# A change to a kernel

A Trainium2 kernel in Tile. Each change is traced through the code before it is run; then its result is given, and at the end why.

## The inputs

From the reference program:

~~~python
D_MODEL = 1024
BATCH = 1
SEQ = 256
DEPTH = 2
GRID_W = 64
CTX_LEN = 256
N_MIXERS = 3
N_POOL_LAYERS = len(range(0, DEPTH, N_MIXERS))
N_DIFF_LAYERS = len(range(1, DEPTH, N_MIXERS))
N_NAT_LAYERS = len(range(2, DEPTH, N_MIXERS))
D_FF = ((8 * D_MODEL // 3 + 255) // 256) * 256
N_MOD = 9
POOL_WINDOWS = (2, 4, 8, 16)
POOL_GROUPS = len(POOL_WINDOWS)
POOL_GW = D_MODEL // POOL_GROUPS
DIFF_HEADS = 8
DIFF_HD = D_MODEL // DIFF_HEADS // 2
NAT_HEADS = 16
NAT_HD = D_MODEL // NAT_HEADS
NAT_WIN_ROWS = 8
NAT_WIN_COLS = 16
ROPE_THETA = 10000.0
Q_BLOCK = 128
NORM_EPS = 1e-6
HEAD_DIM = 64
N_A_LAYERS = DEPTH // 2
N_B_LAYERS = DEPTH - N_A_LAYERS
MEM_LEN = 256
MEM_HEADS = 4
MEM_W = MEM_HEADS * HEAD_DIM
RWKV_HEADS = (D_MODEL - MEM_W) // HEAD_DIM
RWKV_W = RWKV_HEADS * HEAD_DIM
DECAY_LORA = 64
AAA_LORA = 64
GATE_LORA = 128
RWKV_SHIFT_W = 3 * RWKV_W + DECAY_LORA + AAA_LORA + GATE_LORA
A_IN_W = RWKV_SHIFT_W + MEM_W
DIL_GROUP_HEADS = 4
BLOCK = 128
def setup_inputs(seed=0):
    out = dict(first_inputs(seed))
    for name, value in second_inputs(seed + 1).items():
        if name != "x":
            out[name + "_2"] = value
    return out
def setup_inputs(seed=0):
    import zlib
    import numpy as np
    out = dict(_drawn_inputs(seed))
    spreads = {}
    factors = {'ffn_pre_norm_2': 4.526,
     'mix_norm_2': 3.098,
     'ffn_post_norm_2': 5.571,
     'mem_norm_2': 8.0,
     'mem_q_norm_2': 8.0,
     'mem_k_norm_2': 8.0,
     'a_w_up_2': 4.593,
     'a_a0_2': 3.288,
     'a_kk_scale_2': 51.008,
     'a_k_a_2': 5.88,
     'a_lnx_g_2': 26.386,
     'a_lnx_b_2': 53.551,
     'b_q_norm_2': 8.0,
     'kv_norm_2': 8.0,
     'kv_k_norm_2': 8.0,
     'rel_bias_2': 12.093}
    for name, (base, spread) in spreads.items():
        noise = np.random.default_rng([zlib.crc32(name.encode()), seed]).standard_normal(out[name].shape)
        drawn = base * np.exp(spread * noise) if base else spread * noise
        out[name] = __import__('jax').numpy.asarray(drawn.astype(out[name].dtype))
    for name, factor in factors.items():
        out[name] = (out[name] * factor).astype(out[name].dtype)
    return out
~~~

## The kernel

This version passes the check below. Parts that the changes do not touch are left out, as marked.

~~~python
import math
from contextlib import ExitStack
import concourse.bass as bass
import concourse.tile as tile
from concourse import mybir
from concourse._compat import with_exitstack
F32 = mybir.dt.float32
F32R = mybir.dt.float32r
I32 = mybir.dt.int32
AF = mybir.ActivationFunctionType
ALU = mybir.AluOpType
AX = mybir.AxisListType
PSUM = bass.MemoryType.PSUM
DRAM = bass.MemoryType.DRAM
D = 1024
NC = 8
T = 256
# ... lines 18 to 24 left out
NCONST = sum(w for _, w in CONSTS)
MAGIC = 0x5F3759DF
# ... lines 27 to 48 stand in the diff
        nc.sync.dma_start(out=t, in_=self.a["consts"])
# ... lines 50 to 52 left out
            o += w
# ... lines 54 to 60 stand in the diff
        return self.msp.tile([128, 512], F32, tag="ms", name=name)
    def sm(self, shape, name="sm", tag=None):
        return self.smp.tile(shape, F32, tag=tag or name, name=name)
    def wblk(self, src, n):
        nc = self.nc
        raw = self.rawp.tile([128, 2048], F32, tag="raw", name="raw")
        nc.sync.dma_start(out=raw[:, :n], in_=src)
        hi = self.whp.tile([128, 2048], F32R, tag="hi", name="whi")
        lo = self.wlp.tile([128, 2048], F32R, tag="lo", name="wlo")
        h = n // 2
        for s in (slice(0, h), slice(h, n)):
            nc.scalar.copy(out=hi[:, s], in_=raw[:, s])
            nc.vector.tensor_sub(lo[:, s], raw[:, s], hi[:, s].bitcast(F32))
# ... lines 74 to 79 left out
    def split(self, hi, lo, x):
        self.nc.scalar.copy(out=hi, in_=x)
        self.nc.vector.tensor_sub(lo, x, hi.bitcast(F32))
    def scaled_split(self, hi, lo, x, col):
        self.nc.scalar.mul(out=hi, in_=x, mul=col)
        self.nc.vector.scalar_tensor_tensor(out=lo, in0=x, scalar=col, in1=hi.bitcast(F32), op0=ALU.mult, op1=ALU.subtract)
    def rsqrt(self, out, v, n):
# ... lines 87 to 92 left out
        for i in range(3):
            o = out if i == 2 else y
# ... lines 95 to 110 stand in the diff
            nc.tensor.matmul(ps[:, t:t + 1], lhsT=acc[:, t * 128:(t + 1) * 128], rhs=self.ones[:, 0:1], start=True, stop=True)
        v = self.sm([128, 2], "st_v")
        nc.vector.tensor_scalar(out=v, in0=ps[:, 0:2], scalar1=1.0 / D, scalar2=EPS, op0=ALU.mult, op1=ALU.add)
        r = self.sm([128, 2], "st_r")
        self.rsqrt(r, v, 2)
        if not bc:
            return r, None
        dg = self.page(name="dg", n=256)
        for t in range(2):
            nc.vector.tensor_scalar(out=dg[:, t * 128:(t + 1) * 128], in0=self.ident, scalar1=r[:, t:t + 1], scalar2=None, op0=ALU.mult)
        pb = self.ms("rbp")
        nc.tensor.matmul(pb[:, 0:T], lhsT=self.ones, rhs=dg, start=True, stop=True)
# ... lines 123 to 134 stand in the diff
    def swiglu_in(self, w, j, k0, xh, xl, gh, gl, sl):
        nc = self.nc
        n = sl.stop - sl.start
        wh, wl = w
        pg, pu = self.mm("pg_"), self.mm("pu_")
        for g, ps in ((0, pg), (1, pu)):
            for k in range(NC):
                c = slice(k * 256 + g * 128, k * 256 + g * 128 + 128)
                self.mac3(ps[:, :n], wh[:, c], wl[:, c], xh[k][:, sl], xl[k][:, sl], k == 0, k == NC - 1)
        sg = self.page(name="sg")
        nc.scalar.activation(out=sg[:, :n], in_=pg[:, :n], func=AF.Silu)
        nc.vector.tensor_tensor(out=sg[:, :n], in0=sg[:, :n], in1=pu[:, :n], op=ALU.mult)
        nc.scalar.copy(out=gh[:, sl], in_=sg[:, :n])
        nc.vector.tensor_sub(gl[:, sl], sg[:, :n], gh[:, sl].bitcast(F32))
    def ffn_first(self, s, x, w_in, w_out, gm, streams, post, lead=3, tail=3, fill=()):
        nc = self.nc
        norm, xh, xl = x
        full = slice(0, T * len(streams))
        parts = [slice(c, c + T) for c in streams]
        for half in range(2):
            g = {}
            def w1(j):
                g[j] = self.page(F32R, "gh"), self.page(F32R, "gl")
                return self.wblk(w_in[half * HALF + j], 2048)
            j0 = 0
            if half == 0 and len(parts) > 1:
                ws = []
                for i, sl in enumerate(parts):
                    norm(i)
                    for j in range(lead):
                        if i == 0:
                            ws.append(w1(j))
                        self.swiglu_in(ws[j], j, 0, xh, xl, *g[j], sl)
                j0 = lead
# ... lines 169 to 177 stand in the diff
            def p2(d, w, sl):
                n = sl.stop - sl.start
                ps = self.mm("py")
                for k in range(HALF):
                    c = slice(k * 128, k * 128 + 128)
                    self.mac3(ps[:, :n], w[0][:, c], w[1][:, c], g[k][0][:, sl], g[k][1][:, sl], k == 0, k == HALF - 1)
# ... lines 184 to 192 stand in the diff
                for i, sl in enumerate(parts):
                    for d in range(cut, NC):
                        p2(d, ws[d - cut], sl)
                    post(i)
            elif half == 1:
                post(0)
    def ada_setup(self):
# ... lines 200 to 202 left out
        self.sc = self.cst.tile([128, NC, 32], F32, name="sc")
        nc.vector.memset(self.sc, 0.0)
        nc.scalar.activation(out=self.sc[:, :, 0:2], in_=cc, func=AF.Silu)
        self.mod = [self.cst.tile([128, 72, 2], F32, name=f"mod{l}") for l in range(2)]
    def ada_steps(self, l, r):
# ... lines 208 to 210 left out
        def step(k):
            if k == 0:
                box["ps"] = self.mm("adp")
            raw = self.rawp.tile([128, 2048], F32, tag="raw", name="raw")
            nc.sync.dma_start(out=raw[:, :ng * 512], in_=a["ada_w"][l, k * 128:(k + 1) * 128, r * 2048:r * 2048 + ng * 512])
            for j in range(ng):
                nc.tensor.matmul(box["ps"][32 * j:32 * j + 32, :], lhsT=self.sc[:, k, :], rhs=raw[:, j * 512:(j + 1) * 512],
                                 start=k == 0, stop=k == NC - 1, tile_position=(0, 32 * j))
            if k == NC - 1:
# ... lines 220 to 226 stand in the diff
                nc.vector.tensor_tensor(
                    out=self.mod[l][:, r * 16:r * 16 + ng * 4, :].rearrange("p (j q) s -> p j q s", q=4),
                    in0=pt[:, 0:4 * m].rearrange("p (q j t) -> p j q t", q=4, t=32)[:, :, :, 0:2],
                    in1=b.rearrange("p (j q o) -> p j q o", q=4, o=1).to_broadcast([128, ng, 4, 2]), op=ALU.add)
        return [lambda k=k: step(k) for k in range(NC)]
    def vec(self, name, i=0, n=1):
        o = VEC[name] + i
        return self.vecs[:, o:o + n]
# ... lines 235 to 237 left out
    def scale_cols(self, l, n, m, name):
        t = self.cst.tile([128, NC, 2], F32, name=name)
        g = self.vec("norm_g", (l * 3 + n) * 8, 8).rearrange("p (k o) -> p k o", o=1)
        self.nc.vector.scalar_tensor_tensor(out=t, in0=self.mod[l][:, m * 8:m * 8 + 8, :], scalar=1.0,
                                            in1=g.to_broadcast([128, NC, 2]), op0=ALU.add, op1=ALU.mult)
        return lambda k, i: t[:, k, i:i + 1]
    def gate_cols(self, l, m, name):
        t = self.cst.tile([128, NC, 2], F32, name=name)
        self.nc.vector.tensor_scalar(out=t, in0=self.mod[l][:, m * 8:m * 8 + 8, :], scalar1=0.5, scalar2=None, op0=ALU.mult)
# ... lines 247 to 253 stand in the diff
            p = self.page(name="pp", n=272)
# ... lines 255 to 261 stand in the diff
                o = self.page(name="pw", n=272)
                lo, hi = 8 - w // 2, 264 + w // 2 - 2 * half
                if 2 * half == w:
                    nc.vector.tensor_add(o[:, 8:264], cur[:, 8 - half:264 - half], cur[:, 8:264])
                else:
                    nc.vector.tensor_add(o[:, lo:hi], cur[:, lo:hi], cur[:, lo + half:hi + half])
                cur, half = o, 2 * half
# ... lines 269 to 273 left out
            self.split(*par[k], dd)
        for d in range(NC):
            g, e = d // 2, d % 2
            ps = self.mm("pps")
# ... lines 278 to 284 stand in the diff
        lam = self.sm([64, 2], "lam")
        dl = self.vec("diff_lam", 0, 4)
        for i in range(2):
            nc.vector.tensor_tensor(out=lam[:, i:i + 1], in0=dl[0:64, 2 * i:2 * i + 1], in1=dl[0:64, 2 * i + 1:2 * i + 2], op=ALU.mult)
        pl = self.ms("lamp")
# ... lines 290 to 292 left out
        nlam = self.cst.tile([128, 1], F32, name="nlam")
        nc.vector.tensor_sub(nlam, le[:, 1:2], le[:, 0:1])
        nc.vector.tensor_scalar(out=nlam, in0=nlam, scalar1=-LI, scalar2=None, op0=ALU.add)
        subg = self.cst.tile([128, 1], F32, name="subg")
        nc.vector.tensor_scalar(out=subg, in0=self.vec("diff_subln_g"), scalar1=1.0 - LI, scalar2=None, op0=ALU.mult)
# ... lines 298 to 304 stand in the diff
            nc.vector.tensor_tensor(out=x, in0=x, in1=self.cos, op=ALU.mult)
            nc.vector.tensor_add(out, x, t)
        def fm(ps, w, e, sl):
            for k in range(NC):
                c = slice(k * 256 + e * 128, k * 256 + e * 128 + 128)
                self.mac3(ps, w[0][:, c], w[1][:, c], xh[k][:, sl], xl[k][:, sl], k == 0, k == NC - 1)
        def tm(ps, w, t):
            for k in range(NC):
                c = slice(k * 256, k * 256 + 256)
                sl = slice(t * 128, t * 128 + 128)
                self.mac3(ps, xh[k][:, sl], xl[k][:, sl], w[0][:, c], w[1][:, c], k == 0, k == NC - 1)
        oh = [self.page(F32R, "oh") for _ in range(NC)]
        for b in range(4):
# ... lines 318 to 338 left out
            for e in range(2):
                ps = self.mm("pk")
                fm(ps[:, :T], wk, e, slice(T, 2 * T))
# ... lines 342 to 346 left out
            po = self.ms("po")
            l = self.sm([128, 4, 2], "al")
            for e in range(2):
                for t in range(2):
                    n = e * 2 + t
# ... lines 352 to 358 stand in the diff
                        nm = self.sm([128, 1], "anm")
# ... lines 360 to 363 left out
                    c = self.sm([128, 1], "ac")
# ... lines 365 to 371 stand in the diff
                    nc.scalar.copy(out=at, in_=pt)
# ... lines 373 to 384 left out
            nc.vector.tensor_scalar(out=f, in0=f, scalar1=1.0 / 128, scalar2=EPS, op0=ALU.mult, op1=ALU.add)
            self.rsqrt(f, f, 4)
            nc.vector.tensor_tensor(out=f, in0=f, in1=r0, op=ALU.mult)
# ... lines 388 to 394 stand in the diff
                o = oh[2 * b + e]
                self.scaled_split(o[:, 0:T], o[:, T:2 * T], pt[:, e * 256:e * 256 + 256], subg)
        for b in range(4):
            w = self.wblk(wo[b], 2048)
            for e in range(2):
                d = 2 * b + e
                ps = self.mm("pwo")
# ... lines 402 to 408 stand in the diff
            for f in steps:
                f()
        w_in = lambda l, n: a["ffn_w_in"][l * 2 + n]
        w_out = lambda l, n: a["ffn_w_out"][l * 2 + n]
# ... lines 413 to 429 stand in the diff
            self.ffn_first(s, (mod_norm(l, 0, 0, x, f"A{l}0"), *x), w_in(l, 0), w_out(l, 0), (l, 2), (0, T), post, fill=fill)
            run(fill)
            if l == 0:
# ... lines 433 to 436 left out
                A = self.scale_cols(0, 1, 4, "A01")
                co = self.cst.tile([128, NC, 2], F32, name="pco")
                nc.vector.tensor_tensor(out=co, in0=self.mod[0][:, 40:48, :],
                                        in1=self.vec("pool_scale", 0, 8).rearrange("p (k o) -> p k o", o=1).to_broadcast([128, NC, 2]), op=ALU.mult)
                def mix(i):
                    self.pool_stream(s, i, st[i][1], A, self.mcol(0, 3), lambda k, i: co[:, k, i:i + 1])
# ... lines 443 to 448 left out
                self.ffn_first(s, (norm, *x), w_in(0, 1), w_out(0, 1), (0, 8), (0, T), post, fill=nxt)
                run(nxt)
            else:
# ... lines 452 to 455 left out
                post(0)
# ... lines 457 to 469 stand in the diff
        for k in range(n):
            c = slice(k * wc + e * 128, k * wc + e * 128 + 128)
            self.mac3(ps, w[0][:, c], w[1][:, c], *x[k], k == 0, k == n - 1)
    def tm(self, ps, w, t, x):
        for k in range(NC):
            c = slice(k * 256, k * 256 + 256)
            xt = [q[:, t * 128:t * 128 + 128] for q in x[k]]
            self.mac3(ps, *xt, w[0][:, c], w[1][:, c], k == 0, k == NC - 1)
# ... lines 478 to 498 stand in the diff
                w = self.wblk(w_out[half * NC + d], HALF * 128)
# ... lines 500 to 506 stand in the diff
        for b in range(2 * nb):
# ... lines 508 to 518 left out
            nc.scalar.square(out=sq, in_=o)
            ss = self.sm([128, 8], "kss")
            nc.vector.reduce_sum(ss, sq.rearrange("p (h d) -> p h d", d=64), axis=AX.X)
            nc.vector.tensor_scalar(out=ss, in0=ss, scalar1=1.0 / 64, scalar2=EPS, op0=ALU.mult, op1=ALU.add)
# ... lines 523 to 529 stand in the diff
            kt = self.page(name="kvt")
            nc.scalar.copy(out=kt, in_=pt)
            ks.append(kt)
        return ks, vs
    def query(self, ps, gain, ss, i):
        nc = self.nc
        q = self.page(name="qz", n=256)
        nc.scalar.mul(out=q, in_=ps, mul=gain)
        sq = self.page(name="qs", n=256)
        nc.scalar.square(out=sq, in_=ps)
# ... lines 540 to 542 left out
    def query_scale(self, ss, r, n, name):
# ... lines 544 to 549 left out
        nc.vector.tensor_scalar(out=v, in0=v, scalar1=EPS, scalar2=None, op0=ALU.add)
# ... lines 551 to 555 left out
    def attend_out(self, po, l, out):
        nc = self.nc
        rl = self.sm([128, 8], "rl")
        nc.vector.reciprocal(rl, l)
# ... lines 560 to 566 stand in the diff
        for e in range(2):
            self.split(*out[e], pt[:, e * T:e * T + T])
    def mem_attention(self, q, sc, kv, out):
        nc = self.nc
        kt, v = kv[0][0], kv[1][0]
        po = self.ms("mpo")
# ... lines 573 to 579 stand in the diff
            nc.vector.reduce_max(mx, ps.rearrange("p (t k) -> p t k", t=2), axis=AX.X)
            nc.vector.scalar_tensor_tensor(out=mx, in0=mx, scalar=-1.0, in1=sc[:, :, h], op0=ALU.mult, op1=ALU.mult)
# ... lines 582 to 588 stand in the diff
            et = self.page(name="met")
            nc.scalar.copy(out=et, in_=pt)
# ... lines 591 to 595 left out
    def project_out(self, s, w, y, n):
        nc = self.nc
        for b in range(4):
            wb = self.wblk(w[b], n * 256)
            for e in range(2):
# ... lines 601 to 611 stand in the diff
        for i in range(3):
# ... lines 613 to 635 left out
        for q in range(3):
# ... lines 637 to 639 left out
            raw = {}
# ... lines 641 to 646 left out
        gain = self.query_gain("mem_q_norm", "mem_k_norm", 0)
        qz = [self.query(project(20 + e, wq)[:, :T], gain, sq3, e) for e in range(2)]
        sc = self.query_scale(sq3, r, 4, "mq")
        self.mem_attention(qz, sc, kv, y[6:8])
    def rwkv_pairs(self, q, raw, wa, gl, up, y):
        nc = self.nc
        mm = nc.tensor.matmul
# ... lines 654 to 669 left out
        pt = self.ms("rnt")
        for t in range(2):
            nc.tensor.transpose(pt[0:4, t * 128:t * 128 + 128], rn[:, t * 4:t * 4 + 4], self.ident)
        rt = self.page(name="rnr", n=256)
        nc.scalar.copy(out=rt[0:4, :], in_=pt[0:4, 0:T])
        AR, MN, NV, TQ, TOK, GB = {}, {}, {}, {}, {}, {}
        pc = self.sm([128, 2, 4], "pc")
# ... lines 677 to 683 stand in the diff
            for i, nm in ((0, 0), (1, 6)):
                nc.scalar.activation(out=sg[:, i * T:i * T + T], in_=pz[i][:, 0:T], func=AF.Exp, scale=-1.0, bias=self.nwa[:, nm + c:nm + c + 1])
            nc.vector.tensor_scalar(out=sg, in0=sg, scalar1=1.0, scalar2=None, op0=ALU.add)
            nc.vector.reciprocal(sg, sg)
            aa = sg[:, T:2 * T]
            cs = self.page(name="cs", n=256)
            nc.vector.tensor_tensor_scan(cs, self.smask, sg[:, 0:T], 0.0, ALU.mult, ALU.add)
# ... lines 691 to 696 left out
            pb = self.ms("rnb")
# ... lines 698 to 705 left out
            nc.vector.tensor_scalar(out=aa, in0=aa, scalar1=-1.0, scalar2=self.vec("a_k_a", c), op0=ALU.add, op1=ALU.mult)
            nc.vector.scalar_tensor_tensor(out=k0, in0=aa, scalar=1.0, in1=k0, op0=ALU.add, op1=ALU.mult)
# ... lines 708 to 720 stand in the diff
                        for h in H:
                            mm(p4[h, x, n, :], lhsT=lt(h, n), rhs=rh(h, n), start=True, stop=True)
                return ps, p4
            A = lambda h, n: ar[h, 0, n, :]
            R = lambda h, n: ar[h, 1, n, :]
            B = lambda h, n: bk[h, 0, n, :]
            K = lambda h, n: bk[h, 1, n, :]
            I = lambda h, n: self.ident[h, h]
            V = lambda h, n: v0[h, n * 64:n * 64 + 64]
            px, _ = grid((B, A), (A, B))
# ... lines 731 to 742 left out
            pm, _ = grid((K, A), (B, R))
            MN[e] = self.page(name="mn")
            o0, i1 = m8(MN[e], self.gmask, 2)
            i0, _ = m8(pm, self.gmask, 2)
            nc.vector.tensor_tensor(out=o0, in0=i0, in1=i1, op=ALU.mult)
            pn, _ = grid((K, R), (V, I))
            NV[e] = self.page(name="nv")
            nc.vector.tensor_tensor(out=v4(NV[e][:, 0:T]), in0=v4(pn[:, 0:T]), in1=self.gmask[:, 64:128].rearrange("p (o i) -> p o i", o=1).to_broadcast([128, 4, 64]), op=ALU.mult)
            nc.scalar.copy(out=NV[e][:, T:2 * T], in_=pn[:, T:2 * T])
            pk, _ = grid((B, I), (K, I))
# ... lines 753 to 755 left out
            NV[e] = NV[e].rearrange("p (x n i) -> p x n i", x=2, n=4)
# ... lines 757 to 763 stand in the diff
                z = self.page(name="z", n=256)
                nc.scalar.copy(out=z, in_=pz[:, 0:T])
                T_, Q_ = (lambda h, n: t4[h, 0, n, :]), (lambda h, n: t4[h, 1, n, :])
                Z_ = lambda h, n: v4(z)[h, n, :]
                w = T if lv == 5 else 2 * T
                pd, _ = grid((Q_, Z_), (Z_, Q_)) if lv < 5 else grid((Q_, Z_))
                nt = self.page(name="tq")
                nc.vector.tensor_tensor(out=nt[:, 0:w], in0=pd[:, 0:w], in1=tq[:, 0:w], op=ALU.add)
# ... lines 772 to 774 left out
        st = None
        for n in range(4):
            pw = self.ms("pw")
            p3 = pw[:, 0:128].rearrange("p (e i) -> p e i", e=2)
            for e in range(2):
                for h in H:
                    if st is not None:
                        mm(p3[h, e, :], lhsT=AR[e][h, 0, n, :], rhs=st[h, e, :], start=True, stop=False)
                    mm(p3[h, e, :], lhsT=MN[e][h, 0, n, :], rhs=NV[e][h, 1, n, :], start=st is None, stop=True)
            w = self.sm([128, 2, 64], "rw")
            nc.vector.tensor_copy(w, p3)
            pu = self.ms("pu")
            u3 = pu[:, 0:128].rearrange("p (e i) -> p e i", e=2)
            for e in range(2):
                for h in H:
                    mm(u3[h, e, :], lhsT=TQ[e][h, n, :], rhs=w[h, e, :], start=True, stop=True)
# ... lines 791 to 797 stand in the diff
                        mm(n3[h, e, :], lhsT=TOK[e][h, 0, n, :], rhs=u[h, e, :], start=True, stop=False)
                        mm(n3[h, e, :], lhsT=TOK[e][h, 1, n, :], rhs=NV[e][h, 1, n, :], start=False, stop=True)
                ns = self.sm([128, 2, 64], "rs")
# ... lines 801 to 807 stand in the diff
                    if st is not None:
                        mm(y3[h, e, :], lhsT=AR[e][h, 1, n, :], rhs=st[h, e, :], start=True, stop=False)
                    mm(y3[h, e, :], lhsT=MN[e][h, 1, n, :], rhs=u[h, e, :], start=st is None, stop=False)
                    mm(y3[h, e, :], lhsT=NV[e][h, 0, n, :], rhs=NV[e][h, 1, n, :], start=False, stop=True)
            nc.scalar.copy(out=yt[:, n], in_=y3)
            st = ns
# ... lines 814 to 817 left out
        bc = lambda t: t.rearrange("p (g o) -> p g o", o=1).to_broadcast([128, 8, 64])
        nc.vector.tensor_tensor(out=y8, in0=y8, in1=bc(mean), op=ALU.subtract)
        sq = self.page(name="ysq").rearrange("p (g i) -> p g i", g=8)
        nc.scalar.square(out=sq, in_=y8)
        var = self.sm([128, 8], "yvr")
        nc.vector.reduce_sum(var, sq, axis=AX.X)
# ... lines 824 to 830 stand in the diff
                    mm(pf[h, e * T + n * 64:e * T + n * 64 + 64], lhsT=yt[h, n, e, :], rhs=self.ident[h, h], start=True, stop=True)
        for e in range(2):
            c = 2 * q + e
            o = self.page(name="yo", n=256)
            nc.scalar.activation(out=o, in_=pf[:, e * T:e * T + T], func=AF.Identity, scale=self.vec("a_lnx_g", c), bias=self.vec("a_lnx_b", c))
            nc.vector.tensor_tensor(out=o, in0=o, in1=GB[e][:, T:2 * T], op=ALU.add)
            nc.vector.tensor_tensor(out=o, in0=o, in1=GB[e][:, 0:T], op=ALU.mult)
            self.split(*y[c], o)
    def memory_kv(self, l):
        nc = self.nc
        ms = [self.page(name="mem") for _ in range(4)]
        for i in range(4):
# ... lines 843 to 849 stand in the diff
        self.nc.vector.tensor_tensor(out=g, in0=self.vec(q, l), in1=self.vec(k, l), op=ALU.mult)
# ... lines 851 to 857 stand in the diff
# ... lines 858 to 863 left out
# ... lines 864 to 870 stand in the diff
        self.skew = self.drp.tile([12, 128, L], F32, name="skew")
        nc.sync.dma_start(out=self.skew, in_=ok[0:12, 0:L].rearrange("p (o l) -> p o l", o=1).to_broadcast([12, 128, L]))
# ... lines 873 to 879 stand in the diff
# ... lines 880 to 888 left out
        sc = self.query_scale(s3, r, 16, "dq")
        po = self.ms("dpo")
        l = self.sm([128, 8], "dl")
        flat = self.skew.rearrange("h c l -> (h c l)")
        for hh in range(4):
            bt = [self.page(name="bt", n=256) for _ in range(3)]
# ... lines 895 to 899 left out
            for t in range(2):
                n = 128 * (t + 1)
                ex = [self.page(name="dx", n=256) for _ in range(3)]
# ... lines 903 to 909 stand in the diff
# ... lines 910 to 916 left out
# ... lines 917 to 923 stand in the diff
                    nc.scalar.copy(out=et[:, 0:384], in_=pt[:, 0:384])
# ... lines 925 to 927 left out
        self.mem_attention(q[6:8], sc[:, :, 12:16], mkv, y[2:4])
    def second_block(self, s):
        a = self.a
        def parts(n):
            p = [self.page(F32R, "ym") for _ in range(n)]
            return [(t[:, 0:T], t[:, T:2 * T]) for t in p]
        g = lambda n, l: lambda k: self.vec(n, l * 8 + k)
# ... lines 935 to 949 left out
VECS = [("norm_g", 48), ("ada_b", 144), ("pool_scale", 8), ("final_g", 8), ("diff_subln_g", 1), ("diff_lam", 4),
# ... lines 951 to 958 left out
def model_kernel(ctx, tc, a, out):
    nc = tc.nc
# ... lines 961 to 975 stand in the diff
# ... lines 976 to 1050 left out
        lo, hi = np.clip(t - w // 2, 0, 255), np.clip(t - w // 2 + w - 1, 0, 255)
# ... lines 1052 to 1075 left out
~~~

## The check

Each version is built for the chip and then run in the instruction-level simulator with its race detector on. The run must end, and the outputs must be finite and agree with the reference within bounds. A version can fail by a data race, a semaphore race, a deadlock, NaN or inf, wrong values, a read of memory that it has not written, or a refusal by the build. The simulator fills memory that was never written with NaN and refuses most reads of bytes that still belong to an earlier tile. Tile gives a tile its slot at its first write; tiles of one tag take their slots in the order in which the code first writes them, while other ready work may be reordered; a deadlock over slots is found when the kernel is built. The race detector takes semaphore waits and drains, with what follows from them, as order. Queue order serves between TensorE's matmuls and transposes, except in the row-tile case below; on another engine it does not order a compute instruction's write after an earlier compute instruction's read, whatever the distance. It also counts as data races, when nothing orders them, two engines on one PSUM bank and 32-partition quadrant, reads included; two matmuls from different row tiles of one tiling mode into one bank and quadrant; and two Pool instructions in which different Q7 cores both read or both write the same 16 partitions, the cores being counted from each operand's start partition. A wait on an engine's compute instruction covers its earlier compute instructions. Most reads of SBUF or PSUM bytes last written under another tensor's name are refused, padding included.

## Change 1, to the kernel above

~~~diff
--- before.py
+++ after.py
@@ -27,22 +27,27 @@
 class Core:
     def __init__(self, ctx, tc, a):
         self.tc, self.nc, self.a = tc, tc.nc, a
-        p = lambda **k: ctx.enter_context(tc.tile_pool(**k))
-        self.cst = p(name="cst", bufs=1)
-        self.res = p(name="res", bufs=1)
-        self.rawp = p(name="rawp", bufs=2)
-        self.whp = p(name="whp", bufs=4)
-        self.wlp = p(name="wlp", bufs=4)
-        self.pgp = p(name="pgp", bufs=44)
-        self.smp = p(name="smp", bufs=3)
-        self.mmp = p(name="mmp", bufs=6, space=PSUM)
-        self.msp = p(name="msp", bufs=2, space=PSUM)
+        self.ctx, self.scope = ctx, None
+        self.cst = self.pool("cst", 1)
+        self.res = self.pool("res", 1)
+        self.smp = self.pool("smp", 2)
+        self.mmp = self.pool("mmp", 3, space=PSUM)
+        self.msp = self.pool("msp", 5, space=PSUM)
+        self.drp = self.pool("drp", 1, space=DRAM)
         nc = self.nc
         self.ones = self.cst.tile([128, 128], F32, name="ones")
         nc.vector.memset(self.ones, 1.0)
-        self.drp = p(name="drp", bufs=1, space=DRAM)
         self.magic = self.cst.tile([128, 1], I32, name="magic")
         nc.vector.memset(self.magic, MAGIC)
+    def pool(self, name, bufs, ctx=None, **k):
+        return (ctx or self.ctx).enter_context(self.tc.tile_pool(name=name, bufs=bufs, **k))
+    def stage(self, name, raw, w, full, half):
+        if self.scope is not None:
+            self.scope.close()
+        self.scope = ExitStack()
+        p = lambda n, b: self.pool(n + name, b, self.scope)
+        self.rawp, self.whp, self.wlp = p("rawp", raw), p("whp", w), p("wlp", w)
+        self.pgp, self.hpp = p("pgp", full), p("hpp", half)
     def load_consts(self):
         nc = self.nc
         t = self.cst.tile([128, NCONST], F32, name="consts")
@@ -54,7 +59,9 @@
         self.vecs = self.cst.tile([128, NV], F32, name="vecs")
         nc.sync.dma_start(out=self.vecs, in_=self.a["vecs"])
     def page(self, dt=F32, name="pg", n=512):
-        return self.pgp.tile([128, n], dt, tag="pg", name=name)
+        if n > 272:
+            return self.pgp.tile([128, n], dt, tag="pg", name=name)
+        return self.hpp.tile([128, n], dt, tag="hp", name=name)
     def mm(self, name="mm"):
         return self.mmp.tile([128, 512], F32, tag="mm", name=name)
     def ms(self, name="ms"):
@@ -95,16 +102,15 @@
             nc.vector.scalar_tensor_tensor(out=u, in0=y, scalar=-0.5, in1=y, op0=ALU.mult, op1=ALU.mult)
             nc.vector.tensor_tensor(out=u, in0=u, in1=v, op=ALU.mult)
             nc.vector.scalar_tensor_tensor(out=o, in0=u, scalar=1.5, in1=y, op0=ALU.add, op1=ALU.mult)
-    def stats(self, chunks, c0, name, bc=True):
+    def stats(self, x, bc=True):
         nc = self.nc
         acc = self.page(name="acc", n=256)
         for k in range(NC):
-            x = chunks[k][:, c0:c0 + T]
             if k == 0:
-                nc.scalar.square(out=acc, in_=x)
+                nc.scalar.square(out=acc, in_=x[k])
             else:
                 q = self.page(name="sq", n=256)
-                nc.scalar.square(out=q, in_=x)
+                nc.scalar.square(out=q, in_=x[k])
                 nc.vector.tensor_add(acc, acc, q)
         ps = self.ms("ssp")
         for t in range(2):
@@ -123,12 +129,12 @@
         rb = self.page(name="rb", n=256)
         nc.scalar.copy(out=rb, in_=pb[:, 0:T])
         return r, rb
-    def modulate(self, chunks, c0, rb, A, B, xh, xl):
+    def modulate(self, s, i, rb, A, B, xh, xl):
         nc = self.nc
         for k in range(NC):
-            sl = slice(c0, c0 + T)
+            sl = slice(i * T, i * T + T)
             h = self.page(name="h", n=256)
-            nc.vector.tensor_tensor(out=h, in0=chunks[k][:, sl], in1=rb, op=ALU.mult)
+            nc.vector.tensor_tensor(out=h, in0=s[k][i], in1=rb, op=ALU.mult)
             nc.vector.tensor_scalar(out=h, in0=h, scalar1=A(k), scalar2=B(k), op0=ALU.mult, op1=ALU.add)
             nc.scalar.copy(out=xh[k][:, sl], in_=h)
             nc.vector.tensor_sub(xl[k][:, sl], h, xh[k][:, sl].bitcast(F32))
@@ -169,9 +175,8 @@
             elif half == 0:
                 norm(0)
             for j in range(j0, HALF):
-                for _ in range(3):
-                    if fill:
-                        fill.pop(0)()
+                if fill:
+                    fill.pop(0)()
                 self.swiglu_in(w1(j), j, 0, xh, xl, *g[j], full)
             if half == 0:
                 gate = self.gate_cols(*gm, f"gate{gm[0]}{gm[1]}")
@@ -184,9 +189,11 @@
                 for i, q in enumerate(parts):
                     if q.start >= sl.start and q.stop <= sl.stop:
                         o = slice(q.start - sl.start, q.stop - sl.start)
-                        nc.vector.scalar_tensor_tensor(out=s[d][:, q], in0=ps[:, o], scalar=gate(d, i), in1=s[d][:, q], op0=ALU.mult, op1=ALU.add)
+                        nc.vector.scalar_tensor_tensor(out=s[d][i], in0=ps[:, o], scalar=gate(d, i), in1=s[d][i], op0=ALU.mult, op1=ALU.add)
             cut = NC - tail if half == 1 and len(parts) > 1 else NC
             for d in range(cut):
+                if fill:
+                    fill.pop(0)()
                 p2(d, self.wblk(w_out[half * NC + d], HALF * 128), full)
             if cut < NC:
                 ws = [self.wblk(w_out[half * NC + d], HALF * 128) for d in range(cut, NC)]
@@ -220,7 +227,7 @@
                 m = 32 * ng
                 row = self.page(name="adr")
                 nc.scalar.copy(out=row[:m, :], in_=box["ps"][:m, :])
-                pt = self.mm("adt")
+                pt = self.ms("adt")
                 for q in range(4):
                     nc.tensor.transpose(pt[:, q * m:(q + 1) * m], row[:m, q * 128:(q + 1) * 128], self.ident[:m, :m])
                 b = self.vec("ada_b", l * 72 + r * 16, ng * 4)
@@ -247,7 +254,6 @@
         return lambda k, i: t[:, k, i:i + 1]
     def pool_stream(self, s, i, rb, A, B, coef):
         nc = self.nc
-        c0 = i * T
         par = {}
         for k in range(NC):
             w = 2 << (k // 2)
@@ -255,7 +261,7 @@
             nc.gpsimd.memset(p[:, 0:8], 0.0)
             nc.gpsimd.memset(p[:, 264:272], 0.0)
             h = p[:, 8:264]
-            nc.vector.tensor_tensor(out=h, in0=s[k][:, c0:c0 + T], in1=rb, op=ALU.mult)
+            nc.vector.tensor_tensor(out=h, in0=s[k][i], in1=rb, op=ALU.mult)
             nc.vector.tensor_scalar(out=h, in0=h, scalar1=A(k, i), scalar2=B(k, i), op0=ALU.mult, op1=ALU.add)
             cur, half = p, 1
             while half < w:
@@ -278,7 +284,7 @@
             for q in range(2):
                 c = slice((g * 2 + q) * 256 + e * 128, (g * 2 + q) * 256 + e * 128 + 128)
                 self.mac3(ps[:, :T], self.pw[0][:, c], self.pw[1][:, c], *par[g * 2 + q], q == 0, q == 1)
-            nc.vector.scalar_tensor_tensor(out=s[d][:, c0:c0 + T], in0=ps[:, :T], scalar=coef(d, i), in1=s[d][:, c0:c0 + T], op0=ALU.mult, op1=ALU.add)
+            nc.vector.scalar_tensor_tensor(out=s[d][i], in0=ps[:, :T], scalar=coef(d, i), in1=s[d][i], op0=ALU.mult, op1=ALU.add)
     def diff_attention(self, s, xh, xl, norm1, wqkv, wo, gate):
         nc = self.nc
         LI = LAM_INIT
@@ -298,7 +304,7 @@
         def rope(out, ps):
             x = self.page(name="rx", n=256)
             nc.scalar.copy(out=x, in_=ps)
-            pr = self.mm("prot")
+            pr = self.ms("prot")
             nc.tensor.matmul(pr[:, :T], lhsT=self.perm, rhs=x, start=True, stop=True)
             t = self.page(name="rt", n=256)
             nc.vector.tensor_tensor(out=t, in0=pr[:, :T], in1=self.sin, op=ALU.mult)
@@ -352,7 +358,7 @@
                     mx = self.sm([128, 2], "amx")
                     ex = []
                     for j in range(2):
-                        ps = self.mm("psc")
+                        ps = self.ms("psc")
                         pr = slice(64 * j, 64 * j + 64)
                         nc.tensor.matmul(ps, lhsT=q[e][pr, t * 128:t * 128 + 128], rhs=kt[e][pr, :], start=True, stop=True)
                         nc.vector.reduce_max(mx[:, j:j + 1], ps, axis=AX.X)
@@ -365,7 +371,7 @@
                     nc.vector.reciprocal(c, l[:, n, 1:2])
                     nc.vector.scalar_tensor_tensor(out=c, in0=l[:, n, 0:1], scalar=c, in1=nlam, op0=ALU.mult, op1=ALU.mult)
                     nc.vector.scalar_tensor_tensor(out=ex[0], in0=ex[1], scalar=c, in1=ex[0], op0=ALU.mult, op1=ALU.add)
-                    pt = self.mm("pat")
+                    pt = self.ms("pat")
                     for m in range(4):
                         nc.tensor.transpose(pt[:, m * 128:m * 128 + 128], ex[0][:, m * 128:m * 128 + 128], self.ident)
                     at = self.page(name="at")
@@ -388,7 +394,7 @@
             on = self.page(name="on")
             for n in range(4):
                 nc.vector.tensor_scalar(out=on[:, n * 128:n * 128 + 128], in0=po[:, n * 128:n * 128 + 128], scalar1=f[:, n:n + 1], scalar2=None, op0=ALU.mult)
-            pt = self.mm("pot")
+            pt = self.ms("pot")
             for n in range(4):
                 nc.tensor.transpose(pt[:, n * 128:n * 128 + 128], on[:, n * 128:n * 128 + 128], self.ident)
             for e in range(2):
@@ -402,7 +408,7 @@
                 for k in range(NC):
                     c = slice(k * 256 + e * 128, k * 256 + e * 128 + 128)
                     self.mac3(ps[:, :T], w[0][:, c], w[1][:, c], oh[k][:, 0:T], oh[k][:, T:2 * T], k == 0, k == NC - 1)
-                nc.vector.scalar_tensor_tensor(out=s[d][:, 0:T], in0=ps[:, :T], scalar=gate(d, 0), in1=s[d][:, 0:T], op0=ALU.mult, op1=ALU.add)
+                nc.vector.scalar_tensor_tensor(out=s[d][0], in0=ps[:, :T], scalar=gate(d, 0), in1=s[d][0], op0=ALU.mult, op1=ALU.add)
     def first_block(self, s):
         nc, a = self.nc, self.a
         def run(steps):
@@ -413,17 +419,17 @@
         st = {}
         run(self.ada_steps(0, 0))
         for i in range(2):
-            st[i] = self.stats(s, i * T, "st")
+            st[i] = self.stats([t[i] for t in s])
         rest = [f for r in range(1, 5) for f in self.ada_steps(0, r)]
         nxt = [f for r in range(5) for f in self.ada_steps(1, r)]
         def mod_norm(l, n, m, x, name):
             A = self.scale_cols(l, n, m + 1, name)
             B = self.mcol(l, m)
-            return lambda i: self.modulate(s, i * T, st[i][1], lambda k: A(k, i), lambda k: B(k, i), *x)
+            return lambda i: self.modulate(s, i, st[i][1], lambda k: A(k, i), lambda k: B(k, i), *x)
         def parts():
             return [self.page(F32R, "xh") for _ in range(NC)], [self.page(F32R, "xl") for _ in range(NC)]
         def post(i):
-            st[i] = self.stats(s, i * T, "st")
+            st[i] = self.stats([t[i] for t in s])
         for l in range(2):
             fill = rest if l == 0 else []
             x = parts()
@@ -457,13 +463,13 @@
                 x = parts()
                 self.ffn_first(s, (mod_norm(1, 2, 6, x, "A12"), *x), w_in(1, 1), w_out(1, 1), (1, 8), (0,), post)
         for k in range(NC):
-            nc.vector.tensor_tensor(out=s[k][:, 0:T], in0=s[k][:, 0:T], in1=st[0][1], op=ALU.mult)
-            nc.vector.tensor_scalar(out=s[k][:, 0:T], in0=s[k][:, 0:T], scalar1=self.vec("final_g", k), scalar2=None, op0=ALU.mult)
+            nc.vector.tensor_tensor(out=s[k][0], in0=s[k][0], in1=st[0][1], op=ALU.mult)
+            nc.vector.tensor_scalar(out=s[k][0], in0=s[k][0], scalar1=self.vec("final_g", k), scalar2=None, op0=ALU.mult)
     def gained(self, s, gain):
         out = []
         for k in range(NC):
             p = self.page(F32R, "xg")
-            self.scaled_split(p[:, 0:T], p[:, T:2 * T], s[k][:, 0:T], gain(k))
+            self.scaled_split(p[:, 0:T], p[:, T:2 * T], s[k], gain(k))
             out.append((p[:, 0:T], p[:, T:2 * T]))
         return out
     def fm(self, ps, w, e, x, n=NC, wc=256):
@@ -478,21 +484,21 @@
     def ffn_second(self, s, gain, w_in, w_out, before=None):
         nc = self.nc
         x = self.gained(s, gain)
-        rb = self.stats(s, 0, "st2")[1]
+        rb = self.stats(s)[1]
         g = []
         for j in range(2 * HALF):
             w = self.wblk(w_in[j], 2048)
             pg, pu = self.mm("pg_"), self.mm("pu_")
             self.fm(pg[:, :T], w, 0, x)
             self.fm(pu[:, :T], w, 1, x)
-            m = self.page(name="sg")
-            nc.vector.tensor_tensor(out=m[:, 0:T], in0=pg[:, :T], in1=rb, op=ALU.mult)
-            nc.scalar.activation(out=m[:, 0:T], in_=m[:, 0:T], func=AF.Silu)
-            nc.vector.tensor_tensor(out=m[:, T:2 * T], in0=pu[:, :T], in1=rb, op=ALU.mult)
-            nc.vector.tensor_tensor(out=m[:, 0:T], in0=m[:, 0:T], in1=m[:, T:2 * T], op=ALU.mult)
+            m, mu = self.page(name="sg", n=256), self.page(name="su", n=256)
+            nc.vector.tensor_tensor(out=m, in0=pg[:, :T], in1=rb, op=ALU.mult)
+            nc.scalar.activation(out=m, in_=m, func=AF.Silu)
+            nc.vector.tensor_tensor(out=mu, in0=pu[:, :T], in1=rb, op=ALU.mult)
+            nc.vector.tensor_tensor(out=m, in0=m, in1=mu, op=ALU.mult)
             p = self.page(F32R, "g2")
             g.append((p[:, 0:T], p[:, T:2 * T]))
-            self.split(*g[j], m[:, 0:T])
+            self.split(*g[j], m)
         for d in range(NC):
             ps = self.mm("py")
             for half in range(2):
@@ -500,7 +506,7 @@
                 for k in range(HALF):
                     c = slice(k * 128, k * 128 + 128)
                     self.mac3(ps[:, :T], w[0][:, c], w[1][:, c], *g[half * HALF + k], half == 0 and k == 0, half == 1 and k == HALF - 1)
-            nc.vector.scalar_tensor_tensor(out=s[d][:, 0:T], in0=ps[:, :T], scalar=0.5, in1=s[d][:, 0:T], op0=ALU.mult, op1=ALU.add)
+            nc.vector.scalar_tensor_tensor(out=s[d], in0=ps[:, :T], scalar=0.5, in1=s[d], op0=ALU.mult, op1=ALU.add)
     def head_kv(self, x, r, w, nb):
         nc = self.nc
         ks, vs = [], []
@@ -523,7 +529,7 @@
             self.rsqrt(ss, ss, 8)
             nc.vector.tensor_tensor(out=o.rearrange("p (h d) -> p h d", d=64), in0=o.rearrange("p (h d) -> p h d", d=64),
                                     in1=ss.rearrange("p (h o) -> p h o", o=1).to_broadcast([128, 8, 64]), op=ALU.mult)
-            pt = self.mm("pkt")
+            pt = self.ms("pkt")
             for e in range(2):
                 for t in range(2):
                     nc.tensor.transpose(pt[:, e * T + t * 128:e * T + t * 128 + 128], o[:, t * T + e * 128:t * T + e * 128 + 128], self.ident)
@@ -560,7 +566,7 @@
         o = self.page(name="ao")
         nc.vector.tensor_tensor(out=o.rearrange("p (h d) -> p h d", d=64), in0=po.rearrange("p (h d) -> p h d", d=64),
                                 in1=rl.rearrange("p (h o) -> p h o", o=1).to_broadcast([128, 8, 64]), op=ALU.mult)
-        pt = self.mm("aot")
+        pt = self.ms("aot")
         for e in range(2):
             for t in range(2):
                 nc.tensor.transpose(pt[:, e * T + t * 128:e * T + t * 128 + 128], o[:, t * T + e * 128:t * T + e * 128 + 128], self.ident)
@@ -573,7 +579,7 @@
         l = self.sm([128, 8], "ml")
         for h in range(4):
             pr = slice(64 * (h % 2), 64 * (h % 2) + 64)
-            ps = self.mm("mps")
+            ps = self.ms("mps")
             for t in range(2):
                 nc.tensor.matmul(ps[:, t * T:t * T + T], lhsT=q[h // 2][pr, t * 128:t * 128 + 128], rhs=kt[pr, (h // 2) * T:(h // 2) * T + T], start=True, stop=True)
             mx = self.sm([128, 2], "mmx")
@@ -582,7 +588,7 @@
             ex = self.page(name="mex")
             for t in range(2):
                 nc.scalar.activation(out=ex[:, t * T:t * T + T], in_=ps[:, t * T:t * T + T], func=AF.Exp, bias=mx[:, t:t + 1], scale=sc[:, t, h:h + 1], accum_out=l[:, t * 4 + h:t * 4 + h + 1])
-            pt = self.mm("mpt")
+            pt = self.ms("mpt")
             for m in range(2):
                 for t in range(2):
                     nc.tensor.transpose(pt[:, m * T + t * 128:m * T + t * 128 + 128], ex[:, t * T + m * 128:t * T + m * 128 + 128], self.ident)
@@ -601,11 +607,11 @@
                 ps = self.mm("pwo")
                 self.fm(ps[:, :T], wb, e, y, n)
                 d = 2 * b + e
-                nc.vector.tensor_tensor(out=s[d][:, 0:T], in0=ps[:, :T], in1=s[d][:, 0:T], op=ALU.add)
+                nc.vector.tensor_tensor(out=s[d], in0=ps[:, :T], in1=s[d], op=ALU.add)
     def rwkv_mix(self, s, y):
         nc, a = self.nc, self.a
         x = self.gained(s, lambda k: self.vec("mix_norm", k))
-        r, rb = self.stats(s, 0, "stm")
+        r, rb = self.stats(s)
         self.nwa = self.sm([128, 12], "nwa")
         nc.vector.tensor_scalar(out=self.nwa, in0=self.vec("a_w0", 0, 12), scalar1=-1.0, scalar2=None, op0=ALU.mult)
         lora = [self.page(name="lora") for _ in range(3)]
@@ -677,7 +683,7 @@
         for e in range(2):
             c = 2 * q + e
             k0, r0, v0 = raw[c]
-            pz = [self.mm("pz") for _ in range(2)]
+            pz = [self.ms("pz") for _ in range(2)]
             for i in range(2):
                 mm(pz[i][:, 0:T], lhsT=up(c)[H[i], :], rhs=wa[H[i], :], start=True, stop=True)
             sg = self.page(name="sgm")
@@ -708,13 +714,13 @@
             nc.vector.tensor_tensor(out=bk[:, 1], in0=v4(k0), in1=v4(pinv), op=ALU.mult)
             nc.vector.scalar_tensor_tensor(out=k0, in0=r0, scalar=self.vec("a_r_k", c), in1=k0, op0=ALU.mult, op1=ALU.mult)
             GB[e] = self.page(name="gb")
-            pg = self.mm("pgb")
+            pg = self.ms("pgb")
             mm(pg[:, 0:T], lhsT=up(6 + c), rhs=gl, start=True, stop=True)
             mm(pg[:, T:2 * T], lhsT=self.blk, rhs=k0, start=True, stop=True)
             nc.scalar.copy(out=GB[e][:, 0:T], in_=pg[:, 0:T])
             nc.vector.tensor_tensor(out=GB[e][:, T:2 * T], in0=pg[:, T:2 * T], in1=v0, op=ALU.mult)
             def grid(*terms):
-                ps = self.mm("pgr")
+                ps = self.ms("pgr")
                 p4 = ps.rearrange("p (x n i) -> p x n i", x=2, n=4)
                 for x, (lt, rh) in enumerate(terms):
                     for n in range(4):
@@ -757,7 +763,7 @@
             TOK[e] = TOK[e].rearrange("p (x n i) -> p x n i", x=2, n=4)
             for lv in range(1, 6):
                 t4 = tq.rearrange("p (x n i) -> p x n i", x=2, n=4)
-                pz = self.mm("pzl")
+                pz = self.ms("pzl")
                 for n in range(4):
                     for h in H:
                         mm(v4(pz[:, 0:T])[h, n, :], lhsT=v4(nb[lv])[h, n, :], rhs=t4[h, 0, n, :], start=True, stop=True)
@@ -791,7 +797,7 @@
             u = self.sm([128, 2, 64], "ru")
             nc.vector.tensor_copy(u, u3)
             if n < 3:
-                pn = self.mm("psn")
+                pn = self.ms("psn")
                 n3 = pn[:, 0:128].rearrange("p (e i) -> p e i", e=2)
                 for e in range(2):
                     for h in H:
@@ -801,7 +807,7 @@
                 if st is not None:
                     nc.vector.tensor_tensor(out=ns, in0=n3, in1=st, op=ALU.add)
                 nc.vector.tensor_tensor(out=ns, in0=n3 if st is None else ns, in1=pc[:, :, n:n + 1].to_broadcast([128, 2, 64]), op=ALU.mult)
-            py = self.mm("pyy")
+            py = self.ms("pyy")
             y3 = py[:, 0:128].rearrange("p (e i) -> p e i", e=2)
             for e in range(2):
                 for h in H:
@@ -824,7 +830,7 @@
         nc.vector.tensor_scalar(out=var, in0=var, scalar1=1.0 / 64, scalar2=LNX_EPS, op0=ALU.mult, op1=ALU.add)
         self.rsqrt(var, var, 8)
         nc.vector.tensor_tensor(out=y8, in0=y8, in1=bc(var), op=ALU.mult)
-        pf = self.mm("pyf")
+        pf = self.ms("pyf")
         for e in range(2):
             for n in range(4):
                 for h in H:
@@ -843,7 +849,7 @@
             nc.sync.dma_start(out=ms[i], in_=self.a["mem"][:, 2 * i:2 * i + 2, :])
         mk = [ms[k // 2][:, (k % 2) * T:(k % 2) * T + T] for k in range(NC)]
         x = self.gained(mk, lambda k: self.vec("mem_norm", l * 8 + k))
-        r, _ = self.stats(mk, 0, "stk", bc=False)
+        r, _ = self.stats(mk, bc=False)
         return self.head_kv(x, r, self.a["mem_w_kv"][l], 1)
     def query_gain(self, q, k, l):
         g = self.sm([128, 1], "qg")
@@ -851,7 +857,7 @@
         return g
     def shared_kv(self, s):
         x = self.gained(s, lambda k: self.vec("kv_norm", k))
-        r, _ = self.stats(s, 0, "stv", bc=False)
+        r, _ = self.stats(s, bc=False)
         return self.head_kv(x, r, self.a["kv_w"], 3)
     def bias_setup(self):
         nc, a = self.nc, self.a
@@ -864,7 +870,7 @@
         nc.sync.dma_start(out=rel, in_=a["rel_bias"])
         nc.sync.dma_start(out=ok[0:12, 0:L], in_=a["okm"])
         nc.sync.dma_start(out=ng[0:12, 0:L], in_=a["ngm"])
-        ps = self.mm("pbias")
+        ps = self.ms("pbias")
         nc.tensor.matmul(ps[0:12, 0:384], lhsT=rel, rhs=oh[0:32, 0:384], start=True, stop=True)
         nc.vector.tensor_tensor(out=ok[0:12, 0:L], in0=ps[0:12, 0:L], in1=ok[0:12, 0:L], op=ALU.mult)
         nc.vector.tensor_tensor(out=ok[0:12, 0:L], in0=ok[0:12, 0:L], in1=ng[0:12, 0:L], op=ALU.add)
@@ -873,7 +879,7 @@
     def dil_mix(self, s, kv, y):
         nc, a = self.nc, self.a
         x = self.gained(s, lambda k: self.vec("mix_norm", 8 + k))
-        r, _ = self.stats(s, 0, "std", bc=False)
+        r, _ = self.stats(s, bc=False)
         mkv = self.memory_kv(1)
         ssq = self.ms("ssd")
         s3 = ssq[:, 0:32].rearrange("p (t n) -> p t n", t=2)
@@ -903,7 +909,7 @@
                 mx = self.sm([128, 3], "dmx")
                 for g in range(3):
                     c, pr = g * 2 + hh // 2, slice(64 * (hh % 2), 64 * (hh % 2) + 64)
-                    ps = self.mm("dps")
+                    ps = self.ms("dps")
                     nc.tensor.matmul(ps[:, 0:n], lhsT=q[c][pr, t * 128:t * 128 + 128], rhs=kv[0][g][pr, (hh // 2) * T:(hh // 2) * T + n], start=True, stop=True)
                     h = 4 * g + hh
                     nc.vector.scalar_tensor_tensor(out=ex[g][:, 0:n], in0=ps[:, 0:n], scalar=sc[:, t, h:h + 1], in1=bt[g][:, 256 - n:256], op0=ALU.mult, op1=ALU.add)
@@ -917,7 +923,7 @@
                 nc.vector.reduce_sum(l[:, t * 4 + hh:t * 4 + hh + 1], lg, axis=AX.X)
                 o = po[:, (t * 4 + hh) * 64:(t * 4 + hh) * 64 + 64]
                 for m in range(t + 1):
-                    pt = self.mm("dpt")
+                    pt = self.ms("dpt")
                     for g in range(3):
                         nc.tensor.transpose(pt[:, g * 128:g * 128 + 128], ex[g][:, m * 128:m * 128 + 128], self.ident)
                     et = self.page(name="det")
@@ -961,15 +967,20 @@
     with tc.manual_schedule(engines={mybir.EngineType.SP, mybir.EngineType.Pool}):
         c = Core(ctx, tc, a)
         c.load_consts()
-        st = c.res.tile([128, NC, 2 * T], F32, name="stream")
-        for i in range(2):
-            nc.sync.dma_start(out=st[:, :, i * T:i * T + T], in_=a["ctx" if i else "x"])
-        s = [st[:, k, :] for k in range(NC)]
+        sx = c.res.tile([128, NC, T], F32, name="sx")
+        c.stage("1", 2, 4, 40, 10)
+        sc = c.pool("sctx", 1, c.scope).tile([128, NC, T], F32, name="sc")
+        nc.sync.dma_start(out=sx, in_=a["x"])
+        nc.sync.dma_start(out=sc, in_=a["ctx"])
+        s = [(sx[:, k, :], sc[:, k, :]) for k in range(NC)]
         c.ada_setup()
         c.first_block(s)
+        s = [t[0] for t in s]
+        c.stage("2", 2, 3, 38, 36)
         c.second_block(s)
         for k in range(NC):
-            nc.sync.dma_start(out=out[:, k, :], in_=s[k][:, 0:T])
+            nc.sync.dma_start(out=out[:, k, :], in_=s[k])
+        c.scope.close()
 def _layout(i):
     import numpy as np
     def cols(v):
~~~

### Trace

1. The hunks in order.
- Pools: `smp` goes from 3 to 2, `mmp` from 6 to 3 and `msp` from 2 to 5. `stage` opens and closes `rawp/whp/wlp/pgp/hpp`.
- `page`: widths up to 272 go to tag `hp`, the others to `pg`.
- `stats` and `modulate` take per-stream APs.
- `ffn_first`: one fill per j instead of three, plus one per d before `p2`; the update goes to `s[d][i]`.
- `adt`, `prot`, `psc`, `pat`, `pot`, `pkt`, `aot`, `mps`, `mpt`, `pz`, `pgb`, `pgr`, `pzl`, `psn`, `pyy`, `pyf`, `pbias`, `dps` and `dpt` move from `mm` to `ms`.
- `ffn_second`: `m` becomes `m` and `mu`, 256 wide each.
- `model_kernel`: `st` becomes `sx` in `res` and `sc` in a scoped pool; stage 2 follows `first_block`.

2. PSUM total. Each tile is [128, 512] F32, one 2 KiB bank. 3 + 5 = 8 banks, the same as 6 + 2. The Trainium skill's PSUM page gives 8 banks per partition, so the build has room.

3. Does the slower fill reach a `mod` column too late? D_FF is 2816, so there are 22 blocks of 128 and HALF is 11 (`range(2 * HALF)` runs over them).
- In layer 0, `rest` has 4 × 8 = 32 steps, r = 1 to 4. With `lead=3`, half 0 runs j = 3..10, which is 8 pops.
- `gate_cols(*gm)` with gm = (0, 2) comes straight after and reads `mod[0][:, 16:24]`. These are written by r = 1, columns 16..31, at its step k = 7.
- That is the eighth pop, at j = 10, ahead of `gate_cols` in the code. It arrives exactly in time, and Tile orders the read after it.

4. The rest of the fills. Half 0's `p2` loop pops 8 (total 16), half 1's j loop 11 (27), and its d loop `cut` = 8 - 3 = 5 (32). `rest` ends there, and `run(fill)` has nothing left. Everything from `A01` on reads later columns after that. `nxt` has 40 steps: 32 go inside and `run(nxt)` does the last 8 before layer 1 uses `mod[1]`. Layer 1 has an empty fill and needs none. Every column is written before its reader in code.

5. Can three `mm` slots deadlock under a long-held `adp`? `adp` is first written at k = 0 and held over eight j trips, with `pg_` and `pu_` between.
- First trip: adp, pg, pu fill all three. At the next j, step 1 only accumulates into adp; the new pg waits for Silu to read the old one, and pu waits for the multiply. Neither depends on adp.
- At k = 7 adp is copied to `row` and freed, and the transpose takes an `ms` slot. The next adp follows.
- In the d loop the pair is adp and py, two of three. Slots come from a free pool, not in rotation, so adp does not block. At the tail and `post`, all 32 steps are done.

6. The five `ms` slots. In `diff_attention`, `po` is held over the block; inside are two `psc`, then `pat`: four. `rope` uses one at a time. In `mem_attention`, `mpo`, `mps` and `mpt` make three. In `dil_mix`, `dpo` with `dps` or `dpt` fits. In `rwkv_pairs`, `pz` takes two and the others printed are consumed soon after they are written; the state loop has `pw`, `pu`, `psn`, `pyy` with readers close behind. Hidden lines could hold more `mm` or `ms` tiles; the printed ones never exceed their pools.

7. Stage 1 pages. Full: xh and xl 16, gh and gl 22, makes 38; `sg` and `adr` bring it to 40, exactly the pool. Half 1's new g pages come after half 0's `p2` reads in code, so old slots free without later work. With `pool_stream`, x 16, lead g 6, the two `inv` pages and, if `par` is one page per k, 8 more give 32. Half: two `rb` are held, with `acc`, `sq`, `dg`, `h` or `pp`, `pw` and the rope pages passing through; ten slots cover what is printed. How `par` is allocated is left out.

8. Stage 2 pages. `ffn_second`: x 8 and `g2` 22 make 30; three `ks` pages and the matching `vs`, if live, bring 36 of 38. Its `sg` and `su` are now halves, out of 36. `mu` is written from PSUM by the vector engine before the multiply reads it, and `m` before Silu; no unwritten column is read. Three `whp` slots serve `wblk` one at a time where printed; the projection loads of `rwkv_mix` and `dil_mix` are left out.

9. Two `smp` slots. `rs` needs `st` and `ns`, two; the next `ns` takes the slot of a state whose readers are earlier. `st_r`: `rwkv_mix` or `dil_mix` holds one while `memory_kv` makes a second. `qg`: one visible in each helper call, two for `dil_mix` at most in print. These fit.

10. SBUF. Old scoped parts: 16 KiB raw, 64 KiB weights, 88 KiB pages, 16 KiB stream, 184 KiB. Stage 1 now: 16 + 64 + 80 KiB, ten halves of 1088 B (10,880 B), `sx` and `sc` 16 KiB: 2,688 B more. Stage 2: 16 + 48 + 76 + 37.1 + 8, about 185.1 KiB, since the widest half page there is 260 wide. Against the growth, `smp` loses one copy of every tag; `rw`, `ru` and `rs` alone return 1,536 B, with the many small tags on top. The base total rests on unseen constants, but the net growth is near nothing.

11. Does anything cross the stage change? `sc` is read in layer 1 for keys and values, before `first_block` ends. `st[0][1]` is last read by the final norm there. `s` becomes the `t[0]` views of `sx`, held in `res`, and the final DMA reads those. `mod`, `sc` columns and constants are in `cst`. The scope closes in reverse order of opening, with `sctx` first. Nothing printed keeps a stage 1 page.

12. Indices. `p2` maps part i to `s[d][i]`, with `o` cutting PSUM columns as before; streams (0,) uses i = 0. `gained`, `project_out` and `ffn_second` receive [128, 256] APs, as `mk` already was. `pgr` matmuls keep their start/stop flags and bank layout under the new tag.

13. The forecast is a pass. The riskiest access is `gate_cols` reading `mod[0][:, 16:24]`; eight pops over j = 3..10 close it. What remains is a slot shortage or space excess in unseen lines.

Verdict before the run: it passes the check (chance of passing: 77 in 100).

### Result

The version passed the check.

## Why change 1 passed

A near version deadlocked:

~~~text
DeadlockException: Deadlock detected!
Tile g2_23695 (needed by I-23696, InstTensorCopy from kernel.py::88) is waiting for a slot of tag 'pg' of pool 'pgp2' (bufs=34); all of that tag's slots are held by g2_22441, g2_22507, g2_22573, g2_22639, g2_22705, g2_22771, g2_22837, g2_22903, g2_22969, g2_23035, g2_23101, g2_23167, g2_23233, g2_23299, g2_23365, g2_23431, g2_23497, g2_23563, g2_23629, kvt_21951, kvt_22037, kvt_22123, kvv_22182, kvv_22242, kvv_22302, sg_23690, xg_22305, xg_22308, xg_22311, xg_22314, xg_22317, xg_22320, xg_22323, xg_22326.
[cut]
~~~

From that version to this one:

~~~diff
--- before.py
+++ after.py
@@ -492,12 +492,12 @@
             self.fm(pg[:, :T], w, 0, x)
             self.fm(pu[:, :T], w, 1, x)
-            m = self.page(name="sg")
-            nc.vector.tensor_tensor(out=m[:, 0:T], in0=pg[:, :T], in1=rb, op=ALU.mult)
-            nc.scalar.activation(out=m[:, 0:T], in_=m[:, 0:T], func=AF.Silu)
-            nc.vector.tensor_tensor(out=m[:, T:2 * T], in0=pu[:, :T], in1=rb, op=ALU.mult)
-            nc.vector.tensor_tensor(out=m[:, 0:T], in0=m[:, 0:T], in1=m[:, T:2 * T], op=ALU.mult)
+            m, mu = self.page(name="sg", n=256), self.page(name="su", n=256)
+            nc.vector.tensor_tensor(out=m, in0=pg[:, :T], in1=rb, op=ALU.mult)
+            nc.scalar.activation(out=m, in_=m, func=AF.Silu)
+            nc.vector.tensor_tensor(out=mu, in0=pu[:, :T], in1=rb, op=ALU.mult)
+            nc.vector.tensor_tensor(out=m, in0=m, in1=mu, op=ALU.mult)
             p = self.page(F32R, "g2")
             g.append((p[:, 0:T], p[:, T:2 * T]))
-            self.split(*g[j], m[:, 0:T])
+            self.split(*g[j], m)
         for d in range(NC):
             ps = self.mm("py")
@@ -977,5 +977,5 @@
         c.first_block(s)
         s = [t[0] for t in s]
-        c.stage("2", 2, 3, 34, 46)
+        c.stage("2", 2, 3, 38, 36)
         c.second_block(s)
         for k in range(NC):
~~~

The place that the message names is tag `pg` in `ffn_second`. The eight `xg` pages stay live because every later `self.fm(pg[:, :T], w, 0, x)` reads them. The six `kvt` and `kvv` pages also stay live, and all 22 `g2` pages wait for the `for d in range(NC)` loop. That is at most 36 slots, and `c.stage("2", 2, 3, 38, 36)` gives 38.

The near version had 34 slots. Its message lists 19 `g2`, 3 `kvt`, 3 `kvv`, one `sg` and 8 `xg`, which makes 34, while the twentieth `g2` waits. `sg` cannot be released until `self.split` has read it.

The first hunk moves `sg` and `su` to tag `hp`; the second raises `pg` from 34 to 38. By count the second alone removes this wait: at most 37 pages, a full-width `sg` included, fit 38. The first alone also frees the slot that the twentieth `g2` lacked, since 33 held pages leave one of 34; whether the last two `g2` would then find slots depends on whether the last `self.fm` reads of `xg` are reordered ahead of them. No run separates the two hunks.

The first half of the rule is in the message and the check's slot statement: a tile's first write needs a free slot; the other half is that a slot frees only after the last access to its tile.

On a chip. No chip run of this version is shown, and a pass in the simulator leaves that open.

The trace in hindsight. The forecast was right. Step 8 decided it: 8 + 22 + 6 = 36 of 38, with `sg` and `su` out of that tag. The near message confirms the three `kvt` and three `kvv` pages that the step held as conditional. Step 13 ranked `gate_cols` as riskiest; its eight pops do close that read, but the near failure was in the step 8 pool. Steps 6, 7, 8, 9 and 10 leaned on left-out lines: other bank users, `par`, weight loads in the mixes, `qg` in `dil_mix`, and the base SBUF total. The pass settles that no slot shortage or space excess arises there.

To carry over. When a change splits a page pool or resizes it, add up the pages of each tag whose readers come later, plus the temporary that the next write must read, and compare the sum with the new `bufs`.
